# A change to a kernel

A Trainium2 kernel in raw Bass. Each change is traced through the code before it is run; then its result is given, and at the end why.

## The inputs

From the reference program:

~~~python
D_MODEL = 2048
BATCH = 1
SEQ = 128
DEPTH = 1
DEC_BATCH = 1
DEC_SEQ = 512
PAST_LEN = 128
GRID_W = 64
MIX_WIDTH = D_MODEL
GLA_WIDTH = MIX_WIDTH // 2
POOL_WIDTH = MIX_WIDTH - GLA_WIDTH
GLA_HEADS = 4
GLA_DV = GLA_WIDTH // GLA_HEADS
GLA_DK = GLA_DV // 2
GLA_KEY_WIDTH = GLA_HEADS * GLA_DK
GLA_GATE_RANK = 16
GLA_GATE_TEMP = 16.0
GLA_CHUNK = 64
POOL_WINDOWS = (2, 4, 8, 16)
POOL_GROUPS = len(POOL_WINDOWS)
POOL_GROUP_DIM = POOL_WIDTH // POOL_GROUPS
D_FF = ((8 * D_MODEL + 2) // 3 + 255) // 256 * 256
ALPHA = (2 * DEPTH) ** 0.25
BETA = (8 * DEPTH) ** -0.25
LN_EPS = 1e-5
Q_OFF = 0
K_OFF = Q_OFF + GLA_KEY_WIDTH
V_OFF = K_OFF + GLA_KEY_WIDTH
G_OFF = V_OFF + GLA_WIDTH
AF_OFF = G_OFF + GLA_WIDTH
AB_OFF = AF_OFF + GLA_GATE_RANK
P_OFF = AB_OFF + GLA_GATE_RANK
IN_WIDTH = P_OFF + POOL_WIDTH
kernel_name = 'hymba_gla_pool_dit_step'
_drawn_inputs = setup_inputs
def setup_inputs(seed: int = 0) -> dict:
    key = jax.random.key(seed)
    ks = jax.random.split(key, 22)
    nrm = lambda k, shape, s: jax.random.normal(k, shape, jnp.float32) * s
    return {
        'x_prompt': nrm(ks[0], (BATCH, SEQ, D_MODEL), 1.0),
        'x_sample': nrm(ks[1], (DEC_BATCH, DEC_SEQ, D_MODEL), 1.0),
        'state_gla': nrm(ks[2], (DEPTH, 2, DEC_BATCH, GLA_HEADS, GLA_DK, GLA_DV), 0.5),
        'c': nrm(ks[3], (DEC_BATCH, D_MODEL), 1.0),
        'c_ctx': nrm(ks[4], (D_MODEL,), 1.0),
        'ln_in_g': 1.0 + nrm(ks[5], (D_MODEL,), 0.05),
        'ln_in_b': nrm(ks[6], (D_MODEL,), 0.02),
        'w_ada': nrm(ks[7], (DEPTH, D_MODEL, 6 * D_MODEL), 0.5 * D_MODEL ** -0.5),
        'b_ada': nrm(ks[8], (DEPTH, 6 * D_MODEL), 0.02),
        'w_in': nrm(ks[9], (DEPTH, D_MODEL, IN_WIDTH), D_MODEL ** -0.5),
        'w_a2': nrm(ks[10], (DEPTH, 2, GLA_GATE_RANK, GLA_KEY_WIDTH), GLA_GATE_RANK ** -0.5),
        'b_a': nrm(ks[11], (DEPTH, 2, GLA_KEY_WIDTH), 0.5),
        'gla_norm_g': 1.0 + nrm(ks[12], (DEPTH, GLA_WIDTH), 0.05),
        'w_pool': nrm(ks[13], (DEPTH, POOL_GROUPS, POOL_GROUP_DIM, POOL_GROUP_DIM), POOL_GROUP_DIM ** -0.5),
        'pool_scale': 1.0 + nrm(ks[14], (DEPTH, POOL_WIDTH), 0.1),
        'w_out': nrm(ks[15], (DEPTH, MIX_WIDTH, D_MODEL), BETA * MIX_WIDTH ** -0.5),
        'ln1_g': 1.0 + nrm(ks[16], (DEPTH, D_MODEL), 0.05),
        'ln1_b': nrm(ks[17], (DEPTH, D_MODEL), 0.02),
        'w_gu': nrm(ks[18], (DEPTH, D_MODEL, 2 * D_FF), D_MODEL ** -0.5),
        'w_down': nrm(ks[19], (DEPTH, D_FF, D_MODEL), BETA * D_FF ** -0.5),
        'ln2_g': 1.0 + nrm(ks[20], (DEPTH, D_MODEL), 0.05),
        'ln2_b': nrm(ks[21], (DEPTH, D_MODEL), 0.02),
    }
def setup_inputs(seed=0):
    import zlib
    import numpy as np
    out = dict(_drawn_inputs(seed))
    spreads = {}
    factors = {'state_gla': 8.0,
     'gla_norm_g': 21.546,
     'pool_scale': 5.799,
     'ln1_b': 2.814,
     'ln2_b': 2.772}
    for name, (base, spread) in spreads.items():
        noise = np.random.default_rng([zlib.crc32(name.encode()), seed]).standard_normal(out[name].shape)
        drawn = base * np.exp(spread * noise) if base else spread * noise
        out[name] = __import__('jax').numpy.asarray(drawn.astype(out[name].dtype))
    for name, factor in factors.items():
        out[name] = (out[name] * factor).astype(out[name].dtype)
    return out
~~~

## The kernel

This version passes the check below. Parts that the changes do not touch are left out, as marked.

~~~python
import numpy as np
import concourse.bass as bass
from concourse import mybir
F32 = mybir.dt.float32
F32R = mybir.dt.float32r
U32 = mybir.dt.uint32
ALU = mybir.AluOpType
ACT = mybir.ActivationFunctionType
P = 128
D = 2048
KT = D // P
N_PROMPT, N_SAMPLE = 128, 512
T = N_PROMPT + N_SAMPLE
TT = T // P
HALF = T // 2
GRID_W = 64
ROWS = N_SAMPLE // GRID_W
HEADS, DK, DV = 4, 128, 256
# ... lines 19 to 25 left out
GROUPW = 256
D_FF = 5632
FB = D_FF // P
ALPHA = 2.0 ** 0.25
# ... lines 30 to 36 stand in the diff
def unit_plan():
    plan = [("a", 0, 0, A_OFF)]
    def head(h):
        return [("q", h, 0, h * DK), ("k", h, 0, KEYW + h * DK),
                ("v", h, 0, V_OFF + h * DV), ("v", h, 1, V_OFF + h * DV + P)]
    def gate(h):
        return [("g", h, 0, G_OFF + h * DV), ("g", h, 1, G_OFF + h * DV + P)]
    plan += head(0)
    for h in range(1, HEADS):
        plan += gate(h - 1) + head(h)
    plan += [("p", j // 2, j % 2, P_OFF + j * P) for j in range(8)]
    plan += gate(HEADS - 1)
    return plan
PLAN = unit_plan()
assert len(PLAN) == N_IN
KG_ORDER = (2, 3, 0, 1)
C_IDENT, C_TRI, C_ONES, C_IND = 0, 128, 384, 512
C_EPS = 516
# ... lines 55 to 67 left out
L_QE, L_KE, L_ST, L_O, L_AT, L_WA = 4480, 5120, 5760, 8320, 9600, 10240
L_PA, L_PB, L_PC, L_POOLED, L_RC, L_WP, L_STAGE = 10496, 11280, 11920, 12560, 13840, 14480, 14992
PAD = 8
PROW = GRID_W + 2 * PAD
# ... lines 72 to 78 stand in the diff
N_DG = FB // DG
HK = KT // 2
VER = HK * HALF
QUAD = HK * P
B11, B21, B22, T2, T3, T4, T1, B12 = range(8)
X_SLOT = {B21: 0, B22: 2, T2: 1, T3: 3}
SLOT_AFTER = (B21, T2, B22, T3)
PLAIN = 2
N_PLAIN, ITEMS = 8 * PLAIN, 6 * PLAIN
N_PROD = N_PLAIN + 7 * (FB - PLAIN)
N_ITEM = N_PROD - N_PLAIN + ITEMS
A11, A12, A21, A22, S1 = range(5)
W_OF = (A11, A12, A12, A11, A21, A22, S1)
# ... lines 92 to 98 stand in the diff
    if a < HK:
        return HK + (a - 4 if engine == "v" else a), 0
    return (a - HK if engine == "v" else a), 1
def prod_of(n):
    return PLAIN + (n - N_PLAIN) // 7, (n - N_PLAIN) % 7
LOW = 16384
PRO_ROW, PRO_TMP = 0, 1024
H_RING, H_ROW = 0, 2048
# ... lines 107 to 109 left out
STEP = 2048
SECTIONS = ((1, SC), (0, SH))
FIRST_STEPS = 32
RING = 3
# ... lines 114 to 119 left out
def make_schedule():
    steps = []
    for n, (kind, h, j, _) in enumerate(PLAN):
# ... lines 123 to 127 left out
    where = {(k, h, j): n for n, (k, h, j, _) in enumerate(PLAN)}
# ... lines 129 to 179 left out
    for kind, a, b, _ in SCHEDULE:
# ... lines 181 to 186 left out
STAGE_AT = {key: i for i, key in enumerate(STAGE)}
# ... lines 188 to 200 left out
def backbone(nc, x_all, state_gla, w_ada, w_in_b, wa2, w_pool_l, w_out, w_gu_b, w_down, consts,
             vecs, rcnt, rows, y_all, new_state):
    xn_d = nc.dram_tensor("normed_scratch", (TT, P, D), F32, kind="Internal").ap()
# ... lines 204 to 210 left out
    w_out_v = w_out.rearrange("(kg k p) (nb c) -> nb kg p k c", kg=4, k=4, p=P, nb=4)
# ... lines 212 to 216 left out
    x_hi = nc.alloc_sbuf_tensor("x_hi", [P, KT, T], F32R)
    x_lo = nc.alloc_sbuf_tensor("x_lo", [P, KT, T], F32R)
    raw_w = nc.alloc_sbuf_tensor("raw_w", [P, 2, UNIT], F32)
    w_hi = nc.alloc_sbuf_tensor("w_hi", [P, 2, UNIT], F32R)
    w_lo = nc.alloc_sbuf_tensor("w_lo", [P, 2, UNIT], F32R)
# ... lines 222 to 224 left out
    high = nc.alloc_sbuf_tensor("high", [P, HIGH], F32)
    ps = nc.alloc_psum_tensor("ps", [P, 8, 512], F32)
# ... lines 227 to 229 left out
    def cols(c, n):
        return perm[:, c:c + n]
    def lo(c, n):
        return low[:, c:c + n]
# ... lines 234 to 237 left out
    def tiles(ap, w=P):
# ... lines 239 to 249 left out
    def mv(t, i, n=1):
        return cols(C_MV + 4 * t + i, n)
# ... lines 252 to 259 left out
        src = high[:, H_RING:H_RING + STEP] if i % RING == 0 else lo(L_PA + (i % RING - 1) * STEP, STEP)
# ... lines 261 to 263 left out
    u_acc = lo(W_U, 10240).rearrange("p (t c) -> p t c", t=TT)
# ... lines 265 to 279 left out
    def whole(v, part):
        if v == B11:
            return low_r[:, X_FIRST + VER * part:X_FIRST + VER * part + VER]
        if v in X_SLOT:
            return x_flat[part][:, VER * X_SLOT[v]:VER * X_SLOT[v] + VER]
        if v == B12:
            return u_half[:, 0, HK * (1 - part):HK * (1 - part) + HK]
        return u_half[:, part, HK * (v - T4):HK * (v - T4) + HK]
# ... lines 288 to 292 left out
    def by_token(ap):
        return ap.rearrange("p (k t c) -> p k t c", k=HK, t=TT)
    h11, h12, h21, h22 = high[:, 0:VER], raw_version(T2, 0), raw_version(T3, 0), raw_version(B22)
# ... lines 296 to 328 left out
    split_done = sem("split_done")
    unit_used = sem("unit_used")
# ... lines 331 to 364 left out
    mix_split = sem("mix_split")
    u_in = [sem("u_in0"), sem("u_in1")]
    res_gain = sem("res_gain")
    gate_in = [sem("gate_in0"), sem("gate_in1")]
    out_filled = sem("out_filled")
    out_evac = sem("out_evac")
    ln1_moments = sem("ln1_moments")
    ln1_rstd = sem("ln1_rstd")
    scaled = sem("scaled")
    ln1_scale = sem("ln1_scale")
    ln1_normed = sem("ln1_normed")
    xn_out = sem("xn_out")
    turned_v = sem("turned_v")
    turned_s = sem("turned_s")
# ... lines 379 to 416 left out
    OUT_ACC = TT * 4
    FU = N_IN + N_OUT
    def hid_slot(x, j):
        return x[:, DG * (j % 4):DG * (j % 4) + DG, :]
    def hid_raw(j):
# ... lines 422 to 427 stand in the diff
        sp.dma_start(vec(0, N_VEC), vecs).then_inc(consts_in, 16)
        def load_x(t):
            if t >= 3:
                sp.wait_ge(turned, 4 * (t - 2))
# ... lines 432 to 441 left out
        def load_unit(u, src):
            if u >= 2:
                sp.wait_ge(split_done, u - 1)
            sp.dma_start(raw_w[:, u % 2, :], src).then_inc(raw_in[u % 2], 16)
# ... lines 446 to 451 left out
        load_unit(0, w_in_b[0])
# ... lines 453 to 505 left out
        def load_mix(i):
            kt = KG_ORDER[i // 4] * 4 + i % 4
            base = W_MIX + (i % 2) * 2 * T
            if i >= 2:
                sp.wait_ge(mix_split, i - 1)
            key = ("g", kt // 2, kt % 2) if kt < 8 else ("y", kt // 2 - 4, kt % 2)
            at = STAGE_AT[key]
            sp.wait_ge(spilled[at % 2], 16 * spills_before(at + 1, at % 2))
            if kt < 8:
                sp.wait_ge(o_out, 16 * (kt // 2 + 1))
            sp.dma_start(lo(base, T), mix_d[kt]).then_inc(mix_in[i % 2], 16)
# ... lines 517 to 531 stand in the diff
        for x, k in USES["poolmm", 3, 0]:
            sp.wait_ge(filled[x], k + 1)
        load_mix(0)
        load_mix(1)
# ... lines 536 to 542 stand in the diff
                    sp.wait_ge(drained[x], FILLS[x])
                sp.wait_ge(o_out, 16 * HEADS)
                sp.wait_ge(row_out, 16 * 8)
                sp.wait_ge(state_out, 16 * 2 * HEADS)
            if i in (3, 4):
                for t in range(2 * i - 6, 3 * i - 7):
                    sp.dma_start(u_acc[:, t, :], x_t[t]).then_inc(u_in[i - 3], 16)
            if i == 4:
                load_gates(0)
            if i == 5:
                sp.wait_ge(mix_split, KT)
            if i in (5, 7, 11):
                load_gates((i + 1) // 4 if i > 5 else 1)
        def load_quad(i, q):
            b = (0, 1, 0)[i] if i < 3 else i - 1
            unit, half = 2 * b + q // 2, q % 2
            if i == 0:
                sp.wait_ge(split_done, FU - 1 if q >= A21 else FU)
            elif i < 4:
                sp.wait_ge(prod_split, 4 * (i - 1) + (1, 3, 2, 4)[q])
            else:
                sp.wait_ge(prod_split, ITEMS + 7 * (b - 1 - PLAIN) + (4, 3, 5, 6)[q])
# ... lines 565 to 576 stand in the diff
                load_quad(i, q)
        def load_hid(j):
            if j < 2:
                sp.wait_ge(prod_done, N_PROD - 7 + B11 + 1)
# ... lines 581 to 587 left out
        def load_down(j):
            if j < 2:
                sp.wait_ge(prod_split, N_ITEM - 7 + (4 if j == 0 else 6))
            else:
                sp.wait_ge(split_done, FU + j - 1)
# ... lines 593 to 596 left out
        def load_down_rows(nb):
            if nb == 0:
# ... lines 599 to 601 left out
                sp.wait_ge(xn_out, 16 * TT)
# ... lines 603 to 605 left out
            sp.dma_start(u_acc[:, :, c], xn_d.rearrange("t p c -> p t c")[:, :, c]).then_inc(xn_in, 16)
# ... lines 607 to 635 left out
        for i in range(2):
            sp.wait_ge(split_done, FU + 4 * N_DG - 1 + i)
            sp.dma_start(raw_w[:, i, :], rows[4 + i:5 + i, :].to_broadcast([P, D])).then_inc(tail_rows_in, 16)
        for t in range(TT):
            sp.wait_ge(y_done, t + 1)
            sp.dma_start(y_t[t], u_acc[:, t, :]).then_inc(y_out, 16)
        sp.wait_ge(y_out, 16 * TT)
    @block.gpsimd
    def _(pool):
        nc.gpsimd.memset(cols(C_COND, 32 * KT), 0.0).then_inc(cond_zero, 1)
# ... lines 646 to 649 left out
        for b in range(PLAIN, FB):
# ... lines 651 to 654 left out
            nc.gpsimd.tensor_tensor(quad(S1), quad(A21), quad(A22), ALU.add).then_inc(s1_formed, 1)
# ... lines 656 to 670 left out
    def _(act):
        steps = [0]
        def link(ins):
            steps[0] += 1
            ins.then_inc(act_step, 1)
            act.wait_ge(act_step, steps[0])
        def split_in(u):
            s = u % 2
            act.wait_ge(raw_in[s], 16 * (u // 2 + 1))
            if u >= 2:
                act.wait_ge(unit_used, u - 1)
            nc.scalar.activation(w_hi[:, s, :], raw_w[:, s, :], ACT.Copy).then_inc(w_hi_done, 1)
# ... lines 683 to 691 left out
        def normalise(t, tile, moments_done, n):
            act.wait_ge(moments_done, n)
            deviation(t)
            nc.scalar.activation(tile, tile, ACT.Identity, bias=mv(t, 3),
                                 scale=mv(t, 2)).then_inc(normed, 1)
# ... lines 697 to 708 left out
        for q in range(4):
            first_row(2 * q)
            first_row(2 * q + 1)
            for k in range(4 * q, 4 * q + 4):
# ... lines 713 to 717 left out
                nc.scalar.activation(tmp[:, 0:N_PROMPT], xT[:, k, 0:N_PROMPT], ACT.Identity,
                                     bias=fold[:, SH, k, 0:1], scale=fold[:, SC, k, 0:1])
                nc.scalar.activation(tmp[:, N_PROMPT:T], xT[:, k, N_PROMPT:T], ACT.Identity,
                                     bias=fold[:, SH, k, 1:2], scale=fold[:, SC, k, 1:2]).then_inc(h_tmp, 1)
# ... lines 722 to 736 left out
        def evac(n):
            kind, h, j, _ = PLAN[n]
# ... lines 739 to 746 left out
            elif kind in "qk":
# ... lines 748 to 751 left out
                for half in range(2):
                    ins = nc.scalar.activation(half_of(dst, half), zin(n, half), ACT.Copy,
                                               scale=DK ** -0.5 if kind == "q" else 1.0)
# ... lines 755 to 783 left out
        for kind, a, b, uses in SCHEDULE:
# ... lines 785 to 788 left out
            elif kind == "vT":
# ... lines 790 to 794 left out
                nc.scalar.activation(tiles(lo(L_V, TT * DV), DV)[:, :, b * P:(b + 1) * P],
                                     tiles(pair(x)), ACT.Copy).then_inc(drained[x], 1)
            elif kind == "gate":
# ... lines 798 to 803 left out
                nc.scalar.activation(e, e, ACT.Ln, bias=1.0).then_inc(softplus, 1)
            elif kind == "cum":
# ... lines 806 to 811 left out
                nc.scalar.activation(lo(L_E, T), pair(x), ACT.Exp,
                                     scale=-1.0).then_inc(drained[x], 1)
# ... lines 814 to 821 left out
            elif kind == "norm":
                x, k = uses[0]
                act.wait_ge(filled[x], k + 1)
                nc.scalar.activation(lo(L_LA, T), pair(x), ACT.Ln, scale=1.0 / DV,
                                     bias=cols(C_EPS, 1)).then_inc(drained[x], 1)
                act.wait_ge(drained[x], k + 1)
                nc.scalar.activation(lo(L_LA, T), lo(L_LA, T), ACT.Exp, scale=-0.5).then_inc(rms_done, 1)
            elif kind == "poolmm":
                for blk, (x, k) in enumerate(uses):
                    i = STAGE_AT["y", a, blk]
                    stage_free(i)
                    act.wait_ge(filled[x], k + 1)
                    nc.scalar.activation(stage_slot(i), pair(x), ACT.Copy,
                                         scale=vec(V_PSC + 2 * a + blk, 1)).then_inc(drained[x], 1)
                    act.wait_ge(drained[x], k + 1)
                    act.dma_start(mix_d[8 + 2 * a + blk], stage_slot(i)).then_inc(spilled[i % 2], 16)
            elif kind == "adarow":
# ... lines 839 to 845 left out
                nc.scalar.activation(high[:, H_ROW:H_ROW + 512], ps[:, 3, :], ACT.Copy).then_inc(ada_row, 1)
# ... lines 847 to 851 left out
        split_in(N_IN + 2)
        split_in(N_IN + 3)
        for t in range(TT):
# ... lines 855 to 862 stand in the diff
                act.wait_ge(unit_used, FU - 1 if w < 2 else FU)
            else:
                act.wait_ge(prod_done, w - 3 if w < 8 else w + 1)
            if w < ITEMS:
                act.wait_ge(quad_in[PLAIN_Q[w % 4]], 16 * (w // 4 + 1))
            elif i < 2:
                act.wait_ge(quad_in[i], 16 * (b + 2))
            elif i == 2:
                act.wait_ge(s4_formed, b - PLAIN + 1)
            elif i == 3:
                act.wait_ge(s2_formed, b - PLAIN + 1)
            elif i == 4:
                act.wait_ge(s3_formed, b - PLAIN + 1)
            elif i == 5:
                act.wait_ge(quad_in[A22], 16 * (b + 2))
            else:
                act.wait_ge(s1_formed, b - PLAIN + 1)
            src = quad(PLAIN_Q[w % 4] if w < ITEMS else W_OF[i])
            nc.scalar.activation(weight(0, w), src, ACT.Copy).then_inc(prod_hi, 1)
        def round_version(out, src):
            nc.scalar.activation(out, src, ACT.Copy).then_inc(ver_hi, 1)
# ... lines 884 to 890 stand in the diff
                nc.scalar.activation(dst[:, at:at + P], src[:, 0:P], ACT.Identity, bias=fold[:, SH, kt, 0:1],
                                     scale=fold[:, SC, kt, 0:1])
            skip = P if half == 0 else 0
            nc.scalar.activation(dst[:, at + skip:at + HALF], src[:, skip:HALF], ACT.Identity,
                                 bias=fold[:, SH, kt, 1:2], scale=fold[:, SC, kt, 1:2]).then_inc(folded_s, 1)
        def silu_plain(g):
            act.wait_ge(prod_done, 4 * g + 3)
            if g >= 2:
                act.wait_ge(gated, g - 1)
# ... lines 900 to 942 stand in the diff
        act.wait_ge(t_formed, 4)
        round_version(whole(T3, 0), raw_version(T3))
        silu_plain(1)
# ... lines 946 to 948 left out
        def hid_round(j):
# ... lines 950 to 954 left out
            nc.scalar.activation(hid_slot(x_hi, j), hid_raw(j), ACT.Copy).then_inc(hid_hi, 1)
        def down_round(j):
# ... lines 957 to 961 left out
            nc.scalar.activation(w_hi[:, j % 2, :], raw_w[:, j % 2, :], ACT.Copy).then_inc(down_hi, 1)
        for n in range(9, N_PROD):
            b, i = prod_of(n)
            if n > N_PLAIN and i == 1:
# ... lines 966 to 968 left out
            if n - 1 < N_ITEM:
                prod_round(n - 1)
# ... lines 971 to 991 left out
        for t in range(TT):
            act.wait_ge(moments, TT + t + 1)
            nc.scalar.activation(mv(t, 2), mv(t, 1), ACT.Sqrt, bias=cols(C_EPS, 1)).then_inc(scaled, 1)
    @block.vector
    def _(dve):
        steps = [0]
        def link(ins):
            steps[0] += 1
            ins.then_inc(dve_step, 1)
            dve.wait_ge(dve_step, steps[0])
        def split_rest(u):
            s = u % 2
            dve.wait_ge(w_hi_done, u + 1)
            nc.vector.tensor_tensor(w_lo[:, s, :], raw_w[:, s, :], w_hi[:, s, :].bitcast(F32),
                                    ALU.subtract).then_inc(split_done, 1)
        def stats(tile, at, blocks):
            for i in blocks:
                ins = nc.vector.bn_stats(at[:, 6 * i:6 * i + 6], tile[:, 512 * i:512 * i + 512])
            return ins
        def evac_turned(t):
            for b in range(4):
                i = 4 * t + b
                dve.wait_ge(turned, i + 1)
                nc.vector.tensor_copy(xT[:, 4 * b:4 * b + 4, t * P:(t + 1) * P],
                                      tiles(ps[:, 4 + b % 2, :])).then_inc(turned_out, 1)
        def affine(t, tile, gain, shift, done, n):
            dve.wait_ge(normed, n)
            link(nc.vector.tensor_tensor(tile, tile, gain, ALU.mult))
            nc.vector.tensor_tensor(tile, tile, shift, ALU.add).then_inc(done, 1)
        def ln_in(t):
            dve.wait_ge(x_in[t % 3], 16 * (t // 3 + 1))
            link(stats(lo(S_X + (t % 3) * D, D), cols(C_STAT + 24 * (t % 2), 24), range(4)))
            nc.vector.bn_aggr(mv(TT + t, 0, 2), cols(C_STAT + 24 * (t % 2), 24)).then_inc(moments, 1)
        def add_bias(i, q, dst, src, done):
            bias = b_ada_col[:, i, 4 * q:4 * q + 4].unsqueeze(2).to_broadcast([P, 4, 2])
# ... lines 1027 to 1065 left out
        def pool_tile(grp, j):
# ... lines 1067 to 1076 left out
            src, n, s, dst = lo(pa, PPR), PPR, 1, pb
            while s < w:
                n -= s
                link(nc.vector.tensor_tensor(lo(dst, n), src[:, 0:n], src[:, s:s + n], ALU.add))
                src, dst, s = lo(dst, n), (pc if dst == pb else pb), 2 * s
# ... lines 1082 to 1087 left out
            src, n, s, dst = grid, PROW, 1, pb
            while s < w:
# ... lines 1090 to 1092 left out
                src, dst, s = nxt, (pc if dst == pb else pb), 2 * s
# ... lines 1094 to 1112 left out
        for kind, a, b, uses in SCHEDULE:
# ... lines 1114 to 1134 left out
            elif kind == "cum":
# ... lines 1136 to 1148 left out
                nc.vector.tensor_tensor(lo(L_KE, T), lo(L_K, T), lo(L_E, T), ALU.mult).then_inc(ke_done, 1)
            elif kind == "score":
# ... lines 1151 to 1155 left out
                nc.vector.copy_predicated(tiles(lo(L_E3, T)), mask, tiles(pair(xa))).then_inc(drained[xa], 1)
# ... lines 1157 to 1184 left out
            elif kind == "mix":
                for dv, (x, k) in enumerate(uses):
# ... lines 1187 to 1192 left out
                    else:
                        xx, kk = USES["mix", a, 0][dv]
                        dve.wait_ge(drained[xx], kk + 1)
                        nc.vector.tensor_tensor(o, o, pair(x), ALU.add).then_inc(drained[x], 1)
            elif kind == "norm":
                dve.wait_ge(rms_done, a + 1)
                for dv in range(2):
                    o = lo(L_O + dv * T, T)
                    nc.vector.scalar_tensor_tensor(o, o, vec(V_NORM + 2 * a + dv, 1), lo(L_LA, T),
                                                   ALU.mult, ALU.mult).then_inc(o_normed, 1)
# ... lines 1203 to 1208 left out
        for i in range(KT):
            kt = KG_ORDER[i // 4] * 4 + i % 4
            if i == KT - 4:
                dve.wait_ge(unit_used, N_IN)
            elif i % 4 == 0:
                dve.wait_ge(last_part, i // 4 + 1)
            base = W_MIX + (i % 2) * 2 * T
            n_in[i % 2] += 32 if kt < 8 else 16
            dve.wait_ge(mix_in[i % 2], n_in[i % 2])
            if kt < 8:
                link(nc.vector.tensor_tensor(lo(base, T), lo(base, T), lo(base + T, T), ALU.mult))
            split_tile(lo(base, T), kt, mix_split)
            if i in (5, 9, 13):
                split_rest(N_IN + 1 + (i - 5) // 4)
        def prod_rest(n):
            dve.wait_ge(prod_hi, n + 1)
            src = quad(PLAIN_Q[n % 4] if n < ITEMS else W_OF[(n - ITEMS) % 7])
            nc.vector.tensor_tensor(weight(1, n), src, weight(0, n).bitcast(F32),
                                    ALU.subtract).then_inc(prod_split, 1)
        xa, ka = USES["adacol", 11, 0][0]
# ... lines 1229 to 1277 stand in the diff
            src = ps[:, TURN_V[a % 2], 0:HALF]
            dst = (h11, h21, h12)[a // 4 if a < HK else 2]
            at = HALF * (kt % HK)
            if half == 0:
                nc.vector.tensor_scalar(dst[:, at:at + P], src[:, 0:P], fold[:, SC, kt, 0:1],
                                        fold[:, SH, kt, 0:1], ALU.mult, ALU.add)
            skip = P if half == 0 else 0
            nc.vector.tensor_scalar(dst[:, at + skip:at + HALF], src[:, skip:HALF], fold[:, SC, kt, 1:2],
                                    fold[:, SH, kt, 1:2], ALU.mult, ALU.add).then_inc(folded_v, 1)
        def version_rest(out, src, hi, n):
            if n:
                dve.wait_ge(ver_hi, n)
            nc.vector.tensor_tensor(out, src, hi.bitcast(F32), ALU.subtract).then_inc(ver_split, 1)
        def difference(out, a, b):
            nc.vector.tensor_tensor(out, a, b, ALU.subtract).then_inc(t_formed, 1)
        def hidden_plain(g):
            dve.wait_ge(silu_done, g + 1)
            dve.wait_ge(prod_done, 4 * g + 4)
            nc.vector.tensor_tensor(hid_half(PLAIN_PAIR[g], PLAIN_HALF[g]), post_b if g % 2 else sil,
# ... lines 1297 to 1333 stand in the diff
        hidden_plain(0)
        hidden_plain(1)
        dve.wait_ge(t_formed, 4)
        version_rest(whole(T2, 1), raw_version(T2), whole(T2, 0), 6)
        version_rest(whole(T3, 1), raw_version(T3), whole(T3, 0), 7)
        def hid_rest(j):
            dve.wait_ge(hid_hi, j + 1)
            nc.vector.tensor_tensor(hid_slot(x_lo, j), hid_raw(j), hid_slot(x_hi, j).bitcast(F32),
                                    ALU.subtract).then_inc(hid_split, 1)
        def finish(b):
            dve.wait_ge(silu_done, 2 * b + 2)
            dve.wait_ge(posted, 4 * (b - PLAIN) + 4)
            nc.vector.tensor_tensor(hid_half(b, 1), post_b, post_a(b), ALU.mult).then_inc(gated, 1)
        def post(m):
# ... lines 1348 to 1357 left out
            if i == 1:
                dve.wait_ge(first_copy, n + 1)
                dve.wait_ge(gated, 2 * b - 1)
                nc.vector.tensor_tensor(sil, prod_bank(m), a, ALU.add).then_inc(gate_sum, 1)
            elif i == 3:
# ... lines 1363 to 1365 left out
                nc.vector.tensor_tensor(post_b, prod_bank(m - 1), a, ALU.add).then_inc(posted, 1)
            elif i == 4:
                dve.wait_ge(posted, 4 * n + 1)
                nc.vector.tensor_tensor(a, prod_bank(m), a, ALU.add).then_inc(posted, 1)
            elif i == 5:
# ... lines 1371 to 1375 left out
                nc.vector.tensor_tensor(hid_half(b, 0), hid_half(b, 0), sil, ALU.mult).then_inc(gated, 1)
            else:
                dve.wait_ge(posted, 4 * n + 3)
                nc.vector.tensor_tensor(post_b, prod_bank(m), post_b, ALU.add).then_inc(gate_sum, 1)
                nc.vector.tensor_tensor(a, prod_bank(m), a, ALU.add).then_inc(posted, 1)
# ... lines 1381 to 1400 left out
        for nb in range(4):
            at = G_GATE
            for g in range(N_DG):
# ... lines 1404 to 1406 left out
                if g == 6:
                    dve.wait_ge(down_gates_in, 80 * (nb + 1))
                    for i in range(2):
                        row = high[:, at + 512 * i:at + 512 * i + 512]
                        nc.vector.tensor_tensor(row, row, high[:, G_BIAS:G_BIAS + 512],
                                                ALU.add).then_inc(down_gates, 1)
                    dve.wait_ge(down_gates, 2 * nb + 2)
                    dve.wait_ge(xn_in, 16 * (nb + 1))
                    for t in range(TT):
                        blk = u_acc[:, t, nb * 512:nb * 512 + 512]
                        nc.vector.tensor_tensor(blk, blk, high[:, G_LN:G_LN + 512],
                                                ALU.mult).then_inc(ln1_gained, 1)
                    for t in range(TT):
                        blk = u_acc[:, t, nb * 512:nb * 512 + 512]
# ... lines 1421 to 1423 left out
            for t in range(TT):
                i = TT * nb + t
                gate = high[:, at + (0 if t == 0 else 512):at + (0 if t == 0 else 512) + 512]
                blk = u_acc[:, t, nb * 512:nb * 512 + 512]
                acc = ps[:, (i + 7) % 8, :]
# ... lines 1429 to 1451 left out
    def _(pe):
        mm = nc.tensor.matmul
# ... lines 1454 to 1470 left out
        def main_part(n, b):
            part = KG_ORDER[b] if n == N_IN - 1 else b
            for half in range(2):
                for k in range(4 * part, 4 * part + 4):
# ... lines 1475 to 1478 left out
                    xh = x_hi[:, k, half * HALF:(half + 1) * HALF]
                    xl = x_lo[:, k, half * HALF:(half + 1) * HALF]
# ... lines 1481 to 1538 left out
        for kind, a, b, uses in SCHEDULE:
# ... lines 1540 to 1553 left out
            elif kind == "vT":
# ... lines 1555 to 1558 left out
                src = L_STAGE + (STAGE_AT["v", a, b] % 2) * T
# ... lines 1560 to 1633 left out
            elif kind == "poolmm":
                pe.wait_ge(pooled, 2 * a + 2)
                pe.wait_ge(pool_in, 32 * (a + 1))
                for blk, (x, k) in enumerate(uses):
                    take(x, k)
                    for c, n in ((0, 512), (512, T - 512)):
                        for c2 in range(2):
                            ins = pair_mm(x, n, c, lo(L_WP + c2 * 256 + blk * P, P),
                                          lo(L_POOLED + c2 * T + c, n), c2 == 0, c2 == 1)
                    ins.then_inc(filled[x], 1)
            elif kind == "adasum":
# ... lines 1645 to 1647 left out
                mm(pair(x, 512)[0:2, :], group_sum, high[:, H_ROW:H_ROW + 512],
                   start=True, stop=True).then_inc(filled[x], 1)
            elif kind == "adacol":
# ... lines 1651 to 1653 left out
                for kk in range(4):
                    ins = mm(pair(x, 8)[:, 2 * kk:2 * kk + 2], high[:, H_ROW + kk * P:H_ROW + (kk + 1) * P],
                             group_sum, start=True, stop=True)
                ins.then_inc(filled[x], 1)
# ... lines 1658 to 1688 stand in the diff
            if half == 0:
                for t in range(2):
                    nc.tensor.transpose(out[:, t * P:t * P + P], u_acc[:, t, c:c + P], ident)
                ins = nc.tensor.transpose(out[:, 2 * P:HALF], u_acc[0:64, 2, c:c + P], ident[0:64, 0:64])
            else:
                nc.tensor.transpose(out[:, 0:64], u_acc[64:P, 2, c:c + P], ident[64:P, 64:P])
                for t in range(3, TT):
                    at = 64 + (t - 3) * P
                    ins = nc.tensor.transpose(out[:, at:at + P], u_acc[:, t, c:c + P], ident)
            return ins
        def turn_v(a):
            if a >= 2:
                pe.wait_ge(folded_v, a - 1)
            turn_half(TURN_V[a % 2], *turned_of("v", a)).then_inc(turned_v, 1)
        def turn_s(a):
# ... lines 1704 to 1713 stand in the diff
                wh = weight(0, w)[:, k * P:(k + 1) * P]
                wl = weight(1, w)[:, k * P:(k + 1) * P]
                mm(out, wh, version(v, 0, k), start=first and k == 0, stop=False)
                mm(out, wh, version(v, 1, k), start=False, stop=False)
                ins = mm(out, wl, version(v, 0, k), start=False, stop=last and k == HK - 1)
            ins.then_inc(prod_done, 1)
        def plain(n):
            g, i = divmod(n, 4)
            w = n if n < HK else n - 4
            pe.wait_ge(prod_split, w + 1)
            if n == HK:
                pe.wait_ge(folded_s, 2 * HK)
            if n == 12:
# ... lines 1727 to 1749 stand in the diff
                pe.wait_ge(gated, (n - N_PLAIN) // 2 + 1)
                return
            b, i = prod_of(n - 8)
            if i == 0:
# ... lines 1754 to 1758 left out
        for n in range(N_PLAIN, N_PROD):
# ... lines 1760 to 1762 left out
        for nb in range(4):
            for g in range(N_DG):
                j = N_DG * nb + g
                s = j % 2
                pe.wait_ge(split_done, FU + j + 1)
# ... lines 1768 to 1772 left out
                for t in range(TT):
# ... lines 1774 to 1776 left out
                    for k in range(DG):
                        rh = w_hi[:, s, k * 512:(k + 1) * 512]
                        rl = w_lo[:, s, k * 512:(k + 1) * 512]
                        xh = hid_slot(x_hi, j)[:, k, t * P:(t + 1) * P]
                        xl = hid_slot(x_lo, j)[:, k, t * P:(t + 1) * P]
                        begin, end = g == 0 and k == 0, g == N_DG - 1 and k == DG - 1
# ... lines 1783 to 1857 left out
~~~

## The check

Each version is built for the chip and then run in the instruction-level simulator with its race detector on. The run must end, and the outputs must be finite and agree with the reference within bounds. A version can fail by a data race, a semaphore race, a deadlock, NaN or inf, wrong values, a read of memory that it has not written, or a refusal by the build. The simulator fills memory that was never written with NaN and refuses most reads of bytes that still belong to an earlier tile.

## Change 1, to the kernel above

~~~diff
--- before.py
+++ after.py
@@ -30,7 +30,7 @@
 EPS = 1e-5
 UNIT = 2048
 N_IN = 33
-N_OUT = 16
+N_OUT = 20
 SC, SH = 0, 1
 V_OFF, G_OFF, A_OFF, P_OFF = 1024, 2048, 3072, 3104
 K_ARR = 2 * RANK + 1
@@ -72,7 +72,7 @@
 PPR = N_PROMPT + 2 * PAD
 S_XT, S_X = 0, 10240
 W_U, W_MIX = 0, 10240
-W_GATE = (12800, 10240)
+W_ROWS = (12800, 10240)
 X_FIRST, S_TMP = 10240, 15360
 D_RAW = 10240
 DG = 4
@@ -92,7 +92,14 @@
 PLAIN_Q = (A11, A21, A12, A22)
 PLAIN_PAIR, PLAIN_HALF = (0, 1, 1, 0), (0, 0, 1, 1)
 PLAIN_BANK = ((1, 2), (3, 4), (5, 6), (7, 0))
-TURN_V, TURN_S = (0, 6), (7, 5)
+TURN_V, TURN_S = (0, 6), (7, 3, 7, 5)
+SPLIT = 3
+def out_unit(i):
+    if i < 12:
+        return i // 4, i % 4, (0, TT)
+    return 3, i % 4, ((0, SPLIT) if i < 16 else (SPLIT, TT))
+def turn_bank_s(a):
+    return TURN_S[a % 2 + (0 if a < HK else 2)]
 def turned_of(engine, a):
     if a < 4:
         return (a if engine == "v" else 4 + a), 0
@@ -422,6 +429,10 @@
         return lo(D_RAW + DG * T * (j % 2), DG * T).rearrange("p (k c) -> p k c", k=DG)
     def scan_index(h, d):
         return 2 * h + d
+    def gate_row(nb, i):
+        return lo((S_TMP if nb == 3 else W_ROWS[nb % 2]) + 512 * i, 512)
+    def out_row(nb, i):
+        return lo(W_ROWS[nb % 2] + 1024 + 512 * i, 512)
     @block.sync
     def _(sp):
         sp.dma_start(perm[:, 0:C_VEC], consts).then_inc(consts_in, 16)
@@ -517,15 +528,14 @@
             if kt < 8:
                 sp.dma_start(lo(base + T, T), gs_d[kt]).then_inc(mix_in[i % 2], 16)
         def load_gates(nb):
-            base = W_GATE[nb % 2]
             if nb >= 2:
                 sp.wait_ge(out_evac, TT * (nb - 1))
             c = slice(nb * 512, nb * 512 + 512)
             for i in range(2):
-                sp.dma_start(lo(base + 512 * i, 512),
+                sp.dma_start(gate_row(nb, i),
                              mod_d[0, i:i + 1, c].to_broadcast([P, 512])).then_inc(gate_in[nb % 2], 16)
             for i, row in enumerate((6, 0, 1)):
-                sp.dma_start(lo(base + 1024 + 512 * i, 512),
+                sp.dma_start(out_row(nb, i),
                              rows[row:row + 1, c].to_broadcast([P, 512])).then_inc(gate_in[nb % 2], 16)
         n_out = spills_before(len(STAGE), 0), spills_before(len(STAGE), 1)
         sp.wait_ge(pooled, 8)
@@ -536,7 +546,8 @@
         for i in range(2, N_OUT):
             for m in range(4 * i - 6, min(4 * i - 2, KT)):
                 load_mix(m)
-            load_unit(N_IN + i, w_out_v[i // 4, KG_ORDER[i % 4]])
+            nb, kg, _ = out_unit(i)
+            load_unit(N_IN + i, w_out_v[nb, KG_ORDER[kg]])
             if i == 3:
                 for x in range(2):
                     sp.wait_ge(spilled[x], 16 * n_out[x])
@@ -565,12 +576,15 @@
             sp.dma_start(quad(q), w_gu_b[unit, :, QUAD * half:QUAD * half + QUAD]).then_inc(quad_in[q], 16)
         for q in PLAIN_Q:
             load_quad(0, q)
+        def store_normed(tiles):
+            for t in tiles:
+                sp.wait_ge(ln1_normed, t + 1)
+                sp.dma_start(xn_d[t], u_acc[:, t, :]).then_inc(xn_out, 16)
+        store_normed(range(SPLIT))
         load_quad(1, A11)
         load_quad(1, A21)
-        for t in range(TT):
-            sp.wait_ge(ln1_normed, t + 1)
-            sp.dma_start(xn_d[t], u_acc[:, t, :]).then_inc(xn_out, 16)
         load_quad(1, A12)
+        store_normed(range(SPLIT, TT))
         load_quad(1, A22)
         for i in (2, 3):
             for q in PLAIN_Q:
@@ -855,8 +869,15 @@
             act.wait_ge(u_in[0 if t < 2 else 1], 32 if t < 2 else 48)
             nc.scalar.activation(u_acc[:, t, :], u_acc[:, t, :], ACT.Identity, bias=mv(TT + t, 3),
                                  scale=mv(TT + t, 2)).then_inc(x_normed, 1)
-        for u in range(N_IN + 4, FU):
+        for u in range(N_IN + 4, N_IN + 17):
             split_in(u)
+        def ln1_root(t):
+            act.wait_ge(ln1_moments, t + 1)
+            nc.scalar.activation(mv(t, 2), mv(t, 1), ACT.Sqrt, bias=cols(C_EPS, 1)).then_inc(ln1_rstd, 1)
+        def ln1_normalise(t):
+            act.wait_ge(ln1_scale, t + 1)
+            nc.scalar.activation(u_acc[:, t, :], u_acc[:, t, :], ACT.Identity, bias=mv(t, 3),
+                                 scale=mv(t, 2)).then_inc(ln1_normed, 1)
         def prod_round(w):
             b, i = PLAIN + (w - ITEMS) // 7, (w - ITEMS) % 7
             if w < 4:
@@ -884,7 +905,7 @@
         def fold_s(a):
             kt, half = turned_of("s", a)
             act.wait_ge(turned_s, a + 1)
-            src = ps[:, TURN_S[a % 2], 0:HALF]
+            src = ps[:, turn_bank_s(a), 0:HALF]
             dst = (h11, h21, h22)[a // 4 if a < HK else 2]
             at = HALF * (kt % HK)
             if half == 0:
@@ -900,43 +921,51 @@
             out = post_b if g % 2 else sil
             nc.scalar.activation(out, ps[:, PLAIN_BANK[g][0], 0:HALF], ACT.Silu).then_inc(silu_done, 1)
         first, second = slice(0, VER // 2), slice(VER // 2, VER)
-        prod_round(0)
-        prod_round(1)
-        for t in range(TT):
-            act.wait_ge(ln1_moments, t + 1)
-            nc.scalar.activation(mv(t, 2), mv(t, 1), ACT.Sqrt, bias=cols(C_EPS, 1)).then_inc(ln1_rstd, 1)
-            act.wait_ge(ln1_scale, t + 1)
-            nc.scalar.activation(u_acc[:, t, :], u_acc[:, t, :], ACT.Identity, bias=mv(t, 3),
-                                 scale=mv(t, 2)).then_inc(ln1_normed, 1)
+        ln1_root(0)
+        ln1_normalise(0)
+        split_in(N_IN + 17)
+        ln1_root(1)
+        ln1_root(2)
+        ln1_normalise(1)
+        split_in(N_IN + 18)
+        ln1_normalise(2)
+        split_in(N_IN + 19)
         act.wait_ge(folded, 5)
         for a in range(4):
             fold_s(a)
         act.wait_ge(folded_s, 4)
-        act.wait_ge(out_evac, OUT_ACC)
+        act.wait_ge(out_evac, 3 * TT + SPLIT)
         round_version(whole(B11, 0)[:, second], h11[:, second])
+        prod_round(0)
+        prod_round(1)
         act.wait_ge(unit_used, FU)
         for a in range(4, HK):
             fold_s(a)
+        prod_round(2)
         act.wait_ge(folded_v, HK)
         round_version(whole(B21, 0)[:, first], h21[:, first])
         act.wait_ge(folded_s, HK)
         round_version(whole(B21, 0)[:, second], h21[:, second])
-        prod_round(2)
         prod_round(3)
+        ln1_root(3)
+        ln1_normalise(3)
+        ln1_root(4)
+        prod_round(4)
+        ln1_normalise(4)
+        prod_round(5)
         for a in range(HK, 2 * HK):
+            if a == HK + 4:
+                prod_round(6)
             fold_s(a)
+        prod_round(7)
         act.wait_ge(turned_v, 2 * HK)
         act.wait_ge(xn_out, 16 * TT)
         act.wait_ge(folded_v, 2 * HK)
         round_version(whole(B12, 0), by_token(h12))
-        prod_round(4)
-        prod_round(5)
         act.wait_ge(folded_s, 2 * HK)
         round_version(whole(B22, 0), h22)
-        prod_round(6)
         act.wait_ge(t_formed, 1)
         silu_plain(0)
-        prod_round(7)
         act.wait_ge(t_formed, 3)
         act.wait_ge(ver_split, 5)
         round_version(whole(T2, 0), raw_version(T2))
@@ -1229,49 +1258,55 @@
         dve.wait_ge(drained[xa], ka + 1)
         fold_norm(V_LN1, 0, KT)
         stat1 = cols(C_COND, 24 * TT).rearrange("p (t c) -> p t c", t=TT)
+        def evac_out(nb, t):
+            i = TT * nb + t
+            blk = u_acc[:, t, nb * 512:nb * 512 + 512]
+            acc = ps[:, i % 7, :]
+            if nb == 3 and t == SPLIT - 1:
+                dve.wait_ge(unit_used, N_IN + 16)
+            elif t == TT - 1:
+                dve.wait_ge(unit_used, N_IN + (N_OUT if nb == 3 else 4 * nb + 4))
+            else:
+                dve.wait_ge(out_filled, (TT - 1) * nb + t + (0 if nb == 3 and t >= SPLIT else 1))
+            link(nc.vector.tensor_tensor(acc, acc, gate_row(nb, 0 if t == 0 else 1), ALU.mult))
+            nc.vector.scalar_tensor_tensor(blk, blk, ALPHA, acc, ALU.mult, ALU.add).then_inc(out_evac, 1)
+            dve.wait_ge(out_evac, i + 1)
+            ins = stats(u_acc[:, t, :], stat1[:, t], [nb])
+            if nb == 3:
+                link(ins)
+                nc.vector.bn_aggr(mv(t, 0, 2), stat1[:, t]).then_inc(ln1_moments, 1)
+        def ln1_scales(t):
+            dve.wait_ge(ln1_rstd, t + 1)
+            link(nc.vector.reciprocal(mv(t, 2), mv(t, 2)))
+            nc.vector.scalar_tensor_tensor(mv(t, 3), mv(t, 0), -1.0, mv(t, 2), ALU.mult,
+                                           ALU.mult).then_inc(ln1_scale, 1)
         for nb in range(4):
-            base = W_GATE[nb % 2]
             dve.wait_ge(gate_in[nb % 2], 80 * (nb // 2 + 1))
             for i in range(2):
-                link(nc.vector.tensor_tensor(lo(base + 512 * i, 512), lo(base + 512 * i, 512),
-                                             lo(base + 1024, 512), ALU.add))
+                link(nc.vector.tensor_tensor(gate_row(nb, i), gate_row(nb, i), out_row(nb, 0), ALU.add))
             for t in range(TT):
                 blk = u_acc[:, t, nb * 512:nb * 512 + 512]
                 dve.wait_ge(x_normed, t + 1)
-                nc.vector.tensor_tensor(blk, blk, lo(base + 1536, 512), ALU.mult).then_inc(res_gain, 1)
+                nc.vector.tensor_tensor(blk, blk, out_row(nb, 1), ALU.mult).then_inc(res_gain, 1)
             for t in range(TT):
                 blk = u_acc[:, t, nb * 512:nb * 512 + 512]
                 dve.wait_ge(res_gain, TT * nb + t + 1)
-                ins = nc.vector.tensor_tensor(blk, blk, lo(base + 2048, 512), ALU.add)
+                ins = nc.vector.tensor_tensor(blk, blk, out_row(nb, 2), ALU.add)
             link(ins)
             for kg in range(2 if nb == 0 else 0, 3):
-                if nb < 3 or kg < 2:
-                    split_rest(N_IN + 4 * nb + 2 + kg)
-            if nb == 3:
-                prod_rest(0)
-                prod_rest(1)
-            for t in range(TT):
-                i = TT * nb + t
-                gate = lo(base + (0 if t == 0 else 512), 512)
-                blk = u_acc[:, t, nb * 512:nb * 512 + 512]
-                acc = ps[:, i % 7, :]
-                if t < TT - 1:
-                    dve.wait_ge(out_filled, (TT - 1) * nb + t + 1)
-                else:
-                    dve.wait_ge(unit_used, N_IN + 4 * nb + 4)
-                link(nc.vector.tensor_tensor(acc, acc, gate, ALU.mult))
-                nc.vector.scalar_tensor_tensor(blk, blk, ALPHA, acc, ALU.mult, ALU.add).then_inc(out_evac, 1)
-                dve.wait_ge(out_evac, i + 1)
-                ins = stats(u_acc[:, t, :], stat1[:, t], [nb])
-                if nb == 3:
-                    link(ins)
-                    nc.vector.bn_aggr(mv(t, 0, 2), stat1[:, t]).then_inc(ln1_moments, 1)
-                    dve.wait_ge(ln1_rstd, t + 1)
-                    link(nc.vector.reciprocal(mv(t, 2), mv(t, 2)))
-                    nc.vector.scalar_tensor_tensor(mv(t, 3), mv(t, 0), -1.0, mv(t, 2), ALU.mult,
-                                                   ALU.mult).then_inc(ln1_scale, 1)
+                split_rest(N_IN + 4 * nb + 2 + kg)
             if nb < 3:
+                for t in range(TT):
+                    evac_out(nb, t)
                 split_rest(N_IN + 4 * nb + 5)
+        evac_out(3, 0)
+        ln1_scales(0)
+        evac_out(3, 1)
+        evac_out(3, 2)
+        ln1_scales(1)
+        split_rest(N_IN + 17)
+        ln1_scales(2)
+        split_rest(N_IN + 18)
         def fold_v(a):
             kt, half = turned_of("v", a)
             dve.wait_ge(turned_v, a + 1)
@@ -1297,37 +1332,45 @@
                                     ps[:, PLAIN_BANK[g][1], 0:HALF], ALU.mult).then_inc(gated, 1)
         dve.wait_ge(folded, 5)
         first, second = slice(0, VER // 2), slice(VER // 2, VER)
-        for a in range(4):
-            fold_v(a)
+        fold_v(0)
+        fold_v(1)
+        split_rest(N_IN + 19)
+        fold_v(2)
+        fold_v(3)
         dve.wait_ge(folded_v, 4)
-        dve.wait_ge(out_evac, OUT_ACC)
+        dve.wait_ge(out_evac, 3 * TT + SPLIT)
         link(nc.vector.tensor_copy(whole(B11, 0)[:, first], h11[:, first]))
         version_rest(whole(B11, 1)[:, first], h11[:, first], whole(B11, 0)[:, first], 0)
+        prod_rest(0)
+        version_rest(whole(B11, 1)[:, second], h11[:, second], whole(B11, 0)[:, second], 1)
+        prod_rest(1)
         dve.wait_ge(unit_used, FU)
-        fold_v(4)
-        fold_v(5)
-        version_rest(whole(B11, 1)[:, second], h11[:, second], whole(B11, 0)[:, second], 1)
-        fold_v(6)
-        fold_v(7)
+        for a in range(4, HK):
+            fold_v(a)
         version_rest(whole(B21, 1)[:, first], h21[:, first], whole(B21, 0)[:, first], 2)
+        prod_rest(2)
         version_rest(whole(B21, 1)[:, second], h21[:, second], whole(B21, 0)[:, second], 3)
-        prod_rest(2)
+        evac_out(3, 3)
         prod_rest(3)
+        ln1_scales(3)
+        evac_out(3, 4)
+        ln1_scales(4)
+        prod_rest(4)
+        prod_rest(5)
         for a in range(HK, 2 * HK):
+            if a == HK + 4:
+                prod_rest(6)
             fold_v(a)
+        prod_rest(7)
         dve.wait_ge(folded_v, 2 * HK)
         dve.wait_ge(turned_s, 2 * HK)
         dve.wait_ge(xn_out, 16 * TT)
+        version_rest(whole(B12, 1), by_token(h12), whole(B12, 0), 4)
         difference(raw_version(T1), by_token(h12), by_token(h11))
-        prod_rest(4)
-        prod_rest(5)
         dve.wait_ge(folded_s, 2 * HK)
         difference(raw_version(T3), h22, h12)
         dve.wait_ge(t_formed, 1)
         difference(by_token(raw_version(T2)), by_token(h22), raw_version(T1))
-        prod_rest(6)
-        version_rest(whole(B12, 1), by_token(h12), whole(B12, 0), 4)
-        prod_rest(7)
         dve.wait_ge(t_formed, 3)
         version_rest(whole(B22, 1), h22, whole(B22, 0), 5)
         difference(raw_version(T4), by_token(raw_version(T2)), by_token(h21))
@@ -1658,31 +1701,33 @@
         pe.wait_ge(zin_evac, N_IN)
         for x in range(2):
             pe.wait_ge(drained[x], FILLS[x])
-        for nb in range(4):
-            for kg in range(4):
-                u = N_IN + 4 * nb + kg
-                s = u % 2
-                pe.wait_ge(split_done, u + 1)
-                for t in range(TT):
-                    i = TT * nb + t
-                    if kg == 0 and i >= 7:
-                        pe.wait_ge(out_evac, i - 6)
-                    for k in range(4):
-                        kt = KG_ORDER[kg] * 4 + k
-                        if nb == 0:
-                            pe.wait_ge(mix_split, 4 * kg + k + 1)
-                        rh = w_hi[:, s, k * 512:(k + 1) * 512]
-                        rl = w_lo[:, s, k * 512:(k + 1) * 512]
-                        xh = x_hi[:, kt, t * P:(t + 1) * P]
-                        xl = x_lo[:, kt, t * P:(t + 1) * P]
-                        begin, end = kg == 0 and k == 0, kg == 3 and k == 3
-                        mm(ps[:, i % 7, :], xh, rh, start=begin, stop=False)
-                        mm(ps[:, i % 7, :], xh, rl, start=False, stop=False)
-                        ins = mm(ps[:, i % 7, :], xl, rh, start=False, stop=end)
-                    if kg == 3 and t < TT - 1:
-                        ins.then_inc(out_filled, 1)
-                    elif t == TT - 1:
-                        ins.then_inc(unit_used, 1)
+        def out_tile(i, t):
+            nb, kg, tokens = out_unit(i)
+            s = (N_IN + i) % 2
+            acc = ps[:, (TT * nb + t) % 7, :]
+            if t == tokens[0]:
+                pe.wait_ge(split_done, N_IN + i + 1)
+            if kg == 0 and TT * nb + t >= 7:
+                pe.wait_ge(out_evac, TT * nb + t - 6)
+            for k in range(4):
+                kt = KG_ORDER[kg] * 4 + k
+                if nb == 0:
+                    pe.wait_ge(mix_split, 4 * kg + k + 1)
+                rh = w_hi[:, s, k * 512:(k + 1) * 512]
+                rl = w_lo[:, s, k * 512:(k + 1) * 512]
+                xh = x_hi[:, kt, t * P:(t + 1) * P]
+                xl = x_lo[:, kt, t * P:(t + 1) * P]
+                begin, end = kg == 0 and k == 0, kg == 3 and k == 3
+                mm(acc, xh, rh, start=begin, stop=False)
+                mm(acc, xh, rl, start=False, stop=False)
+                ins = mm(acc, xl, rh, start=False, stop=end)
+            if t == tokens[1] - 1:
+                ins.then_inc(unit_used, 1)
+            elif kg == 3:
+                ins.then_inc(out_filled, 1)
+        for i in range(18):
+            for t in range(*out_unit(i)[2]):
+                out_tile(i, t)
         def turn_half(bank, kt, half):
             out = ps[:, bank, 0:HALF]
             c = kt * P
@@ -1704,10 +1749,13 @@
             if a >= 2:
                 pe.wait_ge(folded_s, a - 1)
             else:
-                pe.wait_ge(out_evac, OUT_ACC)
-            turn_half(TURN_S[a % 2], *turned_of("s", a)).then_inc(turned_s, 1)
+                pe.wait_ge(out_evac, 3 * TT + SPLIT)
+            turn_half(turn_bank_s(a), *turned_of("s", a)).then_inc(turned_s, 1)
         def product(out, w, v, n, first, last):
             for k in range(HK):
+                if (n, k) in TURN_AT:
+                    turn_v(TURN_AT[n, k])
+                    turn_s(TURN_AT[n, k])
                 if n < N_PLAIN + 7 and k % 4 == 0:
                     count = {B11: 1 + k // 4, B21: 3 + k // 4, B12: 5, B22: 6, T2: 7, T3: 8, T4: 9, T1: 10}[v]
                     pe.wait_ge(ver_split, count)
@@ -1727,23 +1775,22 @@
                 pe.wait_ge(folded_v, 2 * HK)
             v = (B11, B21)[i // 2] if PLAIN_HALF[g] == 0 else (B12, B22)[i // 2]
             product(ps[:, PLAIN_BANK[g][i % 2], 0:HALF], w, v, n, i < 2, i >= 2)
-        pe.wait_ge(ln1_normed, 3)
-        for a in (0, 2, 4):
-            turn_v(a)
-            turn_v(a + 1)
-            turn_s(a)
-            turn_s(a + 1)
-        plain(0)
-        turn_v(6)
-        turn_v(7)
-        turn_s(6)
-        turn_s(7)
-        plain(1)
-        pe.wait_ge(ln1_normed, TT)
-        for a in range(HK, 2 * HK):
-            turn_v(a)
-            turn_s(a)
-        for n in range(2, N_PLAIN):
+        TURN_AT = {(0, 1): 4, (0, 3): 5, (0, 5): 6, (0, 7): 7}
+        TURN_AT.update({(5 + i // 4, 2 * (i % 4)): HK + i for i in range(HK)})
+        pe.wait_ge(ln1_normed, SPLIT)
+        turn_v(0)
+        turn_s(0)
+        turn_v(1)
+        turn_s(1)
+        for t in range(SPLIT, TT):
+            out_tile(18, t)
+            turn_v(t - 1)
+            turn_s(t - 1)
+        for t in range(SPLIT, TT):
+            out_tile(19, t)
+        for n in range(N_PLAIN):
+            if n == 5:
+                pe.wait_ge(ln1_normed, TT)
             plain(n)
         def bank_free(n):
             if n < N_PLAIN + 8:
~~~

### Trace

**Step 1, inventory of the hunks.**
- `N_OUT` 16→20, so `FU` 49→53 (still odd).
- `W_GATE` becomes `W_ROWS`. `gate_row(3, i)` moves to `S_TMP`=15360; `out_row` keeps base+1024.
- `TURN_S` becomes (7,3,7,5) through `turn_bank_s`: banks 7,3 for a<8, then 7,5. `out_unit` splits nb=3 into units 12–15 (tiles 0–2) and 16–19 (tiles 3–4).
- SP: `load_gates` rows, the unit order, and the `xn_d` stores split 3+2 around `quad` loads.
- ACT: `split_in` 17–19, the LN1 root and normalise calls, and `prod_round` 0–7 are re-placed; two waits drop to `out_evac` 18.
- DVE: `evac_out` and `ln1_scales` become functions, tiles 3,4 move after B21; `prod_rest` and the B12 rest move.
- PE: `out_tile`, transposes interleaved into products 0, 5 and 6 through `TURN_AT`, and `ln1_normed` TT moved to n==5.

**Step 2, unit counts.** The loop `range(2, N_OUT)` loads i up to 19, and `load_mix` ranges are empty past KT. DVE `split_rest` offsets: nb 0 gives 4, then 5; nb 1 gives 6,7,8,9; nb 2 gives 10–13; nb 3 gives 14,15,16; then 17, 18, 19 explicitly. With 1–3 in the mix loop, none is skipped. ACT does 4–16, then 17,18,19 in the same order. Slots: unit 51 is in slot 1 and unit 52 in slot 0, the parity of 47 and 48, so `FU - 1 if w < 2` and `FU - 1 if q >= A21` keep their meaning.

**Step 3, does each evacuation wait for the right count?** `out_filled` rises on kg==3 except on the unit's last tile: 4 each for nb 0–2 makes 12, unit 15 gives 13 and 14 (t=0,1), unit 19 gives 15 (t=3). `evac_out(3,0)` waits 13, t=1 waits 14, t=2 waits `unit_used` N_IN+16, t=3 waits 12+3+0=15, t=4 waits `unit_used` 53. All match. `unit_used` rises once per unit at `t == tokens[1] - 1`.

**Step 4, can the split phase deadlock?** DVE reaches `split_rest(N_IN+16)` before `evac_out(3,0)`. ACT `split_in(49)` needs `unit_used` 48, unit 14 consumed. PE units 12–14 need `out_evac` at most 17-6=11, while 15 are already made, and splits 12–14, made. So it moves. Evacuations 0–2 then follow from unit 15. `split_in(50)` needs `unit_used` 49, unit 15, and comes after `ln1_normalise(0)`, which DVE feeds by `ln1_scales(0)`. ACT roots 1 and 2 are fed by evacuations 1 and 2; `ln1_scales(1)` precedes `split_rest` 17, which ACT has already supplied. PE unit 16 needs `out_evac` 12 and 13. Unit 17 needs `split_done` 51, given by `split_rest` 17. `ln1_scales(2)` precedes `split_rest` 18. This chain has no cycle.

**Step 5, PE at the transposes.** It waits `ln1_normed` 3, then turns a=0,1. `turn_s` waits `out_evac` 18, which three evacuations supply. DVE folds 0 and 1 need only those, then `split_rest(N_IN+19)`. ACT has `split_in(N_IN+19)` before its folds, needing `unit_used` 51 (unit 17). `out_tile(18, 3)` needs `split_done` 52, before the folds on DVE. `turn_v(2)` needs `folded_v` 1. Unit 19 needs 53. It closes.

**Step 6, PSUM banks.** Tiles t=0..4 of nb=3 are banks (15+t)%7 = 1,2,3,4,5. The first turns use 0,6,7,3: bank 3 (t=2) is evacuated at 18, and 0 and 6 earlier. Products 0–3 use banks 1,2, evacuated. Could product 4 meet `fold_s(7)` in bank 3? Product 2 waits `ver_split` 4 on its k=4 trip; that follows `round_version` of B21's second half, behind `act.wait_ge(folded_s, HK)`. Safe. Product 5 writes bank 4 (t=3), and `turn_s(9)` writes bank 5 (t=4), both after `ln1_normed` TT. Product 8 in bank 5 waits `folded_s` 16; product 9 in bank 6 follows product 8's `ver_split` 5, which lies behind `folded_v` 16. Different banks do not collide, and the Trainium skill's PSUM page limits `first_mm` clearing to the written bank, so transposes inside a product leave its group alone.

**Step 7, turns inside products.** Product 0 at k=1 turns a=4 (needs folded 3), k=3 a=5 (4), k=5 a=6 (5), k=7 a=7 (6). Folds 4 and 5 need `unit_used` 53, already produced by PE, and DVE supplies `prod_rest(0)` and `ver_split` 2 beforehand. ACT runs `prod_round(0)` and `(1)` first; their quads need only `split_done`. Product 5 turns 8–11, product 6 turns 12–15. Both engines do fold 11, then item 6, then fold 12. Product 6 needs `prod_split` 7, produced before fold 12, so no cycle.

**Step 8, SP against ACT.** The order is quads 0, stores 0–2, A11 (`prod_split` 1), A21 (2), A12 (3), stores 3,4, A22 (4). `prod_round(4)` needs A11's second load and `prod_done` 1; it stands before `ln1_normalise(4)`, and A11 does not wait for that store. `prod_round(7)` needs A22 after `ln1_normed` 5, which ACT passed before `prod_round(5)`. `prod_round(6)` needs A12, issued before the stores.

**Step 9, late evacuation against memory.** B11 occupies 10240 + 2·2560 = 15360 exclusive, so `gate_row(3)` at 15360–16384 survives it and ends at `LOW`. `out_row(3)` at 11264–12800 is read before `out_evac` 18, so both B11 writers may overwrite it. The DMA into `S_TMP` happens at i=11; stage slots 14992–16272 had their spills awaited at i==3. Are `sil` or `post_b` in that space? Their definitions are left out, but `silu_plain(0)` follows `t_formed` 1, which DVE produces after `evac_out(3, 4)`. B21 overwrites x space only after `unit_used` 53 on both engines. The raw versions' addresses are left out; h21 writes still follow that same wait.

**Step 10, LN1 and u_acc.** Half 0 transposes read tiles 0,1 and rows 0–63 of tile 2, covered by `ln1_normed` 3; half 1 follows 5. B12 overwrites u_acc: ACT has itself waited `turned_s` 16 in its last fold, DVE waits it explicitly, and both wait `xn_out` 80, all five stores in full. The moved B12 rest remains the fifth `ver_split` and waits `ver_hi` 4; ACT reaches B12 without needing `t_formed`. Items 0–7 keep index order on both engines, so `prod_hi` and `prod_split` counts remain true.

**Step 11, forecast.** No fault follows from the printed lines. The riskiest new access is the late `evac_out(3, 3)` and `(3, 4)` reading gate rows and banks 4,5 while products have begun; the move to `S_TMP` and the n==5 wait on `ln1_normed` TT close it. What remains uncertain is the unseen placement of raw versions in low memory. The version is expected to pass.

Verdict before the run: it passes the check (chance of passing: 88 in 100).

### Result

The version passed the check. It also gave the right result on a Trainium2 chip.

## Why change 1 passed

A near version deadlocked:

~~~text
DeadlockException: Deadlock detected!
simulate(): machine quiescent with 13 timeline(s) still parked — deadlock:
  Core 0: DVE waits for PE, PE waits for DVE.
  Core 0: DVE is stuck at I-5610 (TensorScalarPtr, kernel.py:1319): turned_v (Sem185) is 12 and must be >= 13. PE I-13854 (Matmult, kernel.py:1740) would add 1, but comes 3 instructions after I-13851, where PE is stuck; 3 more instructions would add to it.
  Core 0: PE is stuck at I-13851 (EventSemaphore, just before kernel.py:1737): prod_split (Sem201) is 6 and must be >= 7. DVE I-5626 (TensorTensor, kernel.py:1254) would add 1, but comes 8 instructions after I-5610, where DVE is stuck; 299 more instructions would add to it.
[cut]
~~~

From that version to this one:

~~~diff
--- before.py
+++ after.py
@@ -955,5 +955,8 @@
         prod_round(5)
         for a in range(HK, 2 * HK):
+            if a == HK + 4:
+                prod_round(6)
             fold_s(a)
+        prod_round(7)
         act.wait_ge(turned_v, 2 * HK)
         act.wait_ge(xn_out, 16 * TT)
@@ -962,8 +965,6 @@
         act.wait_ge(folded_s, 2 * HK)
         round_version(whole(B22, 0), h22)
-        prod_round(6)
         act.wait_ge(t_formed, 1)
         silu_plain(0)
-        prod_round(7)
         act.wait_ge(t_formed, 3)
         act.wait_ge(ver_split, 5)
@@ -1358,8 +1359,12 @@
         prod_rest(5)
         for a in range(HK, 2 * HK):
+            if a == HK + 4:
+                prod_rest(6)
             fold_v(a)
+        prod_rest(7)
         dve.wait_ge(folded_v, 2 * HK)
         dve.wait_ge(turned_s, 2 * HK)
         dve.wait_ge(xn_out, 16 * TT)
+        version_rest(whole(B12, 1), by_token(h12), whole(B12, 0), 4)
         difference(raw_version(T1), by_token(h12), by_token(h11))
         dve.wait_ge(folded_s, 2 * HK)
@@ -1367,7 +1372,4 @@
         dve.wait_ge(t_formed, 1)
         difference(by_token(raw_version(T2)), by_token(h22), raw_version(T1))
-        prod_rest(6)
-        version_rest(whole(B12, 1), by_token(h12), whole(B12, 0), 4)
-        prod_rest(7)
         dve.wait_ge(t_formed, 3)
         version_rest(whole(B22, 1), h22, whole(B22, 0), 5)
~~~

The place most easily broken is product 6. `TURN_AT` puts transposes 8–11 inside product 5 and 12–15 inside product 6, so PE cannot issue transpose 12 until it has passed `pe.wait_ge(prod_split, w + 1)` with w=6, that is `prod_split` 7. Only `prod_rest(6)` gives the seventh, and it waits for `prod_round(6)`, the seventh `prod_hi`.

Here `if a == HK + 4:` places item 6 before fold 12 on both ACT and DVE. Folds 8–11 need only product 5's transposes, so both queues reach item 6. `prod_round(6)` itself needs `prod_done` 3 and the second `A12` load, whose wait is `prod_split` 3.

In the near version `prod_rest(6)` stood after all eight folds. Its message shows DVE parked with `turned_v` at 12, needing 13: `fold_v(12)`. PE is parked at I-13851 with `prod_split` at 6, needing 7. The supplier, I-5626, comes 8 instructions after stuck I-5610; the missing transpose I-13854 comes 3 after I-13851. Each holds what the other needs. `prod_round(6)` likewise stood after ACT's folds; moving DVE's half alone would leave `prod_rest(6)` waiting for it (not run).

The rule comes from the code's waits and the message.

The trace in hindsight. The forecast was right, and step 7 decided it: "Both engines do fold 11, then item 6, then fold 12" is exactly what the near version lacked. Step 1 is false where its ACT line says "two waits drop to `out_evac` 18": ACT has one such wait; DVE and PE have one each, three in all. The other counts checked hold.

Step 2's "none is skipped" rests on left-out lines for the DVE split of output unit 0. Step 9 left the raw versions' addresses open. The simulator pass settles that doubt for the checker; the chip run shows a right result there.

To carry over. When work is interleaved inside a product on PE, check that every wait at that product's start is supplied, on each feeding engine, before that engine waits for the interleaved work.
